# A change to a kernel

A Trainium2 kernel in Tile. Each change is traced through the code before it is run; then its result is given, and at the end why.

## The inputs

From the reference program:

~~~python
D_MODEL = 1024
BATCH = 1
SEQ = 256
DEPTH = 4
N_MIXERS = 3
N_CONV_LAYERS = (DEPTH + 2) // 3
N_DIL_LAYERS = (DEPTH + 1) // 3
N_RWKV_LAYERS = DEPTH // 3
CONV_WIDTH = 31
DIL_GROUPS = ((128, 1), (512, 4), (2048, 16))
DIL_HEADS = 16
DIL_HEAD_DIM = D_MODEL // DIL_HEADS
REL_BUCKETS = 32
REL_MAX_DIST = 2048
RWKV_HEAD = 64
RWKV_HEADS = D_MODEL // RWKV_HEAD
DECAY_LORA = 64
ICLR_LORA = 64
GATE_LORA = 128
RWKV_GN_EPS = 64e-5
MEM_LEN = 256
XATTN_HEADS = 4
XATTN_HEAD_DIM = D_MODEL // XATTN_HEADS
D_FF = 4 * D_MODEL
DEEPNORM_ALPHA = (2 * DEPTH) ** 0.25
DEEPNORM_BETA = (8 * DEPTH) ** -0.25
LN_EPS = 1e-5
kernel_name = "hybrid_conv_dilattn_rwkv7_deepnorm"
F32 = jnp.float32
~~~

The reference program's inputs, by name, type and shape:

~~~text
x: float32 [1, 256, 1024]
mem: float32 [1, 256, 1024]
rel_bias: float32 [32, 16]
a_w_in: float32 [2, 1024, 2048]
a_b_in: float32 [2, 2048]
a_dw: float32 [2, 31, 1024]
a_dw_b: float32 [2, 1024]
a_ln_g: float32 [2, 1024]
a_ln_b: float32 [2, 1024]
a_w_out: float32 [2, 1024, 1024]
a_b_out: float32 [2, 1024]
b_w_qkv: float32 [1, 1024, 9216]
b_w_out: float32 [1, 1024, 1024]
c_mu: float32 [1, 6, 1024]
c_w_rkv: float32 [1, 3, 1024, 1024]
c_w0: float32 [1, 1024]
c_w1: float32 [1, 1024, 64]
c_w2: float32 [1, 64, 1024]
c_a0: float32 [1, 1024]
c_a1: float32 [1, 1024, 64]
c_a2: float32 [1, 64, 1024]
c_g1: float32 [1, 1024, 128]
c_g2: float32 [1, 128, 1024]
c_k_k: float32 [1, 1024]
c_k_a: float32 [1, 1024]
c_r_k: float32 [1, 16, 64]
c_lnx_g: float32 [1, 1024]
c_lnx_b: float32 [1, 1024]
c_w_out: float32 [1, 1024, 1024]
x_w_q: float32 [4, 1024, 1024]
x_w_kv: float32 [4, 1024, 2048]
x_w_out: float32 [4, 1024, 1024]
m_w1: float32 [4, 1024, 4096]
m_w2: float32 [4, 4096, 1024]
ln_g: float32 [4, 3, 1024]
ln_b: float32 [4, 3, 1024]
~~~

## The kernel

This version passes the check below. Parts that the changes do not touch are left out, as marked.

~~~python
import math
from contextlib import ExitStack
import numpy as np
import concourse.bass as bass
import concourse.tile as tile
from concourse import mybir
from concourse._compat import with_exitstack
F32 = mybir.dt.float32
F32R = mybir.dt.float32r
I32 = mybir.dt.int32
AF = mybir.ActivationFunctionType
OP = mybir.AluOpType
AX = mybir.AxisListType
PSUM = bass.MemoryType.PSUM
P = 128
D = 1024
S = 256
KC = D // P
NT = S // P
DEPTH = 4
CW = 31
TAPS_PE = ((0, 0, 0, 8), (0, 10, 14, 14))
TAPS_SB = ((0, 0, 0, 0), (0, 0, 1, 1))
XH = 4
XE = 256
DFF = 4096
ALPHA = (2 * DEPTH) ** 0.25
LN_EPS = 1e-5
DIL = ((128, 1), (512, 4), (2048, 16))
DH = 16
DE = D // DH
BUCKETS = 32
REL_MAX = 2048
TW = 384
BIG = 1e30
RN = 64
GN_EPS = 64e-5
C0 = math.exp(-0.5)
RATIO = 4
SKEW = 3
TAIL = 2
FU = 3
LOP = 0
HB = 5
def bcast(ap, n=P):
    return bass.AP(tensor=ap.tensor, offset=ap.offset, ap=[[0, n]] + [list(x) for x in ap.ap])
def turns(work):
    work = list(work)
    while work:
        for g in list(work):
            try:
                next(g)
            except StopIteration:
                work.remove(g)
            else:
                yield
def weave(main, side=None, ratio=1):
    n = 0
    for _ in main:
        n += 1
        if side is not None and n % ratio == 0:
            next(side, None)
    for _ in side or ():
        pass
class Trunk:
    def __init__(self, ctx, tc, t):
        self.tc, self.nc, self.t = tc, tc.nc, t
        pool = lambda name, bufs, **kw: ctx.enter_context(tc.tile_pool(name=name, bufs=bufs, **kw))
        self.cst = pool("cst", 1)
        self.wp = pool("wp", 9)
        self.sb = pool("sb", 1)
        self.sm = pool("sm", 3)
        self.ps = pool("ps", 1, space=PSUM)
        self.dr = pool("dr", 1, space=bass.MemoryType.DRAM)
        nc = self.nc
        self.lo_eng = nc.vector
        ident = self.cst.tile([P, P], F32, name="ident")
        nc.gpsimd.memset(ident, 0.0)
        nc.gpsimd.affine_select(out=ident, in_=ident, compare_op=OP.not_equal, fill=1.0, base=0,
                                pattern=[[-1, P]], channel_multiplier=1)
        self.ident = ident
        ones = self.cst.tile([P, P], F32, name="ones")
        nc.vector.memset(ones, 1.0)
        self.ones = ones
        onesr = self.cst.tile([1, P], F32R, name="onesr")
        nc.scalar.copy(out=onesr, in_=ones[:1, :])
        self.onesr = onesr
        self.x = [self.cst.tile([P, D], F32, name=f"x{i}") for i in range(NT)]
        self.n = 0
    def A(self):
        return self.ps.tile([P, 512], F32, name="psA", tag="A", bufs=4)
    def B(self):
        return self.ps.tile([P, 512], F32, name="psB", tag="B", bufs=2)
    def T(self):
        return self.ps.tile([P, 512], F32, name="psT", tag="T", bufs=2)
    def g2(self, dt=F32):
        return self.sb.tile([P, 512], dt, name="g2", tag="g2", bufs=9)
    def xt(self):
        h = self.sb.tile([P, KC, S], F32R, name="xth", tag="xth", bufs=2)
        l = self.sb.tile([P, KC, S], F32R, name="xtl", tag="xtl", bufs=2)
        return h, l
    def chunk(self, src, shape, rows=P):
        nc = self.nc
        f = self.wp.tile([P, 1024], F32, name="ws", bufs=3)
        h = self.wp.tile([P, 1024], F32R, name="wh")
        l = self.wp.tile([P, 1024], F32R, name="wl")
        view = lambda a: a if shape is None else a.rearrange("p (a b) -> p a b", a=shape[0])
        nc.sync.dma_start(view(f)[:rows], src)
        nc.scalar.copy(out=h[:rows], in_=f[:rows])
        self.n += 1
        eng = nc.gpsimd if LOP and self.n % LOP == 0 else self.lo_eng
        eng.tensor_tensor(l[:rows], f[:rows], h.bitcast(F32)[:rows], op=OP.subtract)
        return view(h), view(l)
    def rows(self, w, k):
        return self.chunk(w[k * P:(k + 1) * P, :], None)
    def colunit(self, w, c0):
        return [self.chunk(w[q * 512:(q + 1) * 512, c0:c0 + 256].rearrange("(k p) n -> p k n", p=P), (4, 256))
                for q in range(2)]
    def split(self, hi, lo, src):
        self.nc.scalar.copy(out=hi, in_=src)
        self.nc.vector.tensor_tensor(lo, src, hi.bitcast(F32), op=OP.subtract)
    def gemm_tok(self, xt, t, ws, ps, k0=0, first=True, last=True):
        nc = self.nc
        xh, xl = xt
        n = len(ws)
        every = tuple(range(len(ps)))
        steps = [(k, every) for k in range(n)]
        if last:
            steps = steps[:-TAIL] + [(k, (j,)) for j in every for k in range(n - TAIL, n)]
        for k, js in steps:
            hi, lo = ws[k]
            a, b = xh[:, k0 + k, t * P:(t + 1) * P], xl[:, k0 + k, t * P:(t + 1) * P]
            for i, (l, r) in enumerate(((a, hi), (a, lo), (b, hi))):
                for j in js:
                    nc.tensor.matmul(ps[j], l, r[:, j * 512:(j + 1) * 512],
                                     start=first and k == 0 and i == 0, stop=last and k == n - 1 and i == 2)
    def gemm_feat(self, xt, unit, ps, toks=slice(0, S)):
        nc = self.nc
        xh, xl = xt[0][:, :, toks], xt[1][:, :, toks]
        for c in range(2):
            for k in range(KC):
                hi, lo = unit[k // 4]
                a, b = hi[:, k % 4, c * P:(c + 1) * P], lo[:, k % 4, c * P:(c + 1) * P]
                for i, (l, r) in enumerate(((a, xh[:, k, :]), (a, xl[:, k, :]), (b, xh[:, k, :]))):
                    nc.tensor.matmul(ps[:, c * S + toks.start:c * S + toks.stop], l, r, start=k == 0 and i == 0,
                                     stop=k == KC - 1 and i == 2)
    def gemm_unit(self, xt, unit, ps):
        nc = self.nc
        xh, xl = xt
        for m in range(2):
            for k in range(KC):
                hi, lo = unit[k // 4]
                a, b = xh[:, k, m * P:(m + 1) * P], xl[:, k, m * P:(m + 1) * P]
                for i, (l, r) in enumerate(((a, hi), (a, lo), (b, hi))):
                    nc.tensor.matmul(ps[:, m * 256:(m + 1) * 256], l, r[:, k % 4, :],
                                     start=k == 0 and i == 0, stop=k == KC - 1 and i == 2)
    def first_units(self, xt, t, units):
# ... lines 158 to 160 left out
        for n, unit in enumerate(units):
# ... lines 162 to 164 left out
            for k in range(KC):
                hi, lo = unit[k // 4]
                a, b = xh[:, k, t * P:(t + 1) * P], xl[:, k, t * P:(t + 1) * P]
                for i, (l, r) in enumerate(((a, hi), (a, lo), (b, hi))):
                    nc.tensor.matmul(out[-1][:, o], l, r[:, k % 4, :], start=k == 0 and i == 0,
                                     stop=k == KC - 1 and i == 2)
        return out
    def transposes(self, src4):
        pt = self.T()
        for i, b in enumerate(src4):
            self.pe_last = self.nc.tensor.transpose(pt[:, i * P:(i + 1) * P], b, self.ident).ins
        return pt
    def to_xt(self, xt, src, t):
        xh, xl = xt
        for q in range(2):
            pt = self.transposes([src[:, (4 * q + i) * P:(4 * q + i + 1) * P] for i in range(4)])
            self.split(xh[:, 4 * q:4 * q + 4, t * P:(t + 1) * P], xl[:, 4 * q:4 * q + 4, t * P:(t + 1) * P],
                       pt.rearrange("p (a b) -> p a b", a=4))
    def rsqrt(self, out, var, eps, n, pool=None):
        v = self.nc.vector
        pool = pool or self.sm
        a = pool.tile([P, n], F32, name="rs_a", tag=f"rs_a{n}")
        i = pool.tile([P, n], I32, name="rs_i", tag=f"rs_i{n}")
        s = pool.tile([P, n], F32, name="rs_s", tag=f"rs_s{n}")
# ... lines 189 to 191 left out
        if n == 1:
            v.tensor_scalar(a, var, eps, -0.5, op0=OP.add, op1=OP.mult)
            for _ in range(3):
                v.tensor_scalar(s, out, out, a, op0=OP.mult, op1=OP.mult)
                v.tensor_scalar(out, s, 1.5, out, op0=OP.add, op1=OP.mult)
            return
        v.tensor_scalar(a, a, -0.5, None, op0=OP.mult)
        for _ in range(3):
# ... lines 200 to 202 left out
    def load_gb(self, layer, which):
        g = self.sb.tile([P, D], F32, name="lng", tag="lng", bufs=1)
        b = self.sb.tile([P, D], F32, name="lnb", tag="lnb", bufs=1)
        self.nc.sync.dma_start(g, bcast(self.t["ln_g"][layer, which]))
        self.nc.sync.dma_start(b, bcast(self.t["ln_b"][layer, which]))
        return g, b
    def norm(self, t, ps, gb, xt):
        nc, v, x = self.nc, self.nc.vector, self.x[t]
        g, b = gb
        st = self.sm.tile([P, 2, 6], F32, name="bnst", tag="bnst")
        mv = self.sm.tile([P, 2], F32, name="bnmv", tag="bnmv")
        rs = self.sm.tile([P, 1], F32, name="bnrs", tag="bnrs")
        for j in range(2):
            xs = x[:, j * 512:(j + 1) * 512]
            v.scalar_tensor_tensor(xs, xs, ALPHA, ps[j], op0=OP.mult, op1=OP.add)
            v.bn_stats(st[:, j, :], xs)
        v.bn_aggr(mv, st)
        self.rsqrt(rs, mv[:, 1:2], LN_EPS, 1)
        for j in range(2):
            xs = x[:, j * 512:(j + 1) * 512]
            v.scalar_tensor_tensor(xs, xs, mv[:, 0:1], g[:, j * 512:(j + 1) * 512], op0=OP.subtract, op1=OP.mult)
            v.scalar_tensor_tensor(xs, xs, rs, b[:, j * 512:(j + 1) * 512], op0=OP.mult, op1=OP.add)
        if xt is not None:
            self.to_xt(xt, x, t)
    def project(self, oxt, w, gb, xt, pre=None):
        ws = [self.rows(w, k) for k in range(KC)]
        for t in range(NT):
            ps = [self.A(), self.A()]
            if pre is not None:
                pre(ps)
            self.gemm_tok(oxt, t, ws, ps, first=pre is None)
            self.norm(t, ps, gb, xt)
    def mem_t(self, pool=None, spare=False):
        if spare:
            mt = (self.sb.tile([P, KC, S], F32R, name="mth", tag="kt", bufs=2),
                  self.sb.tile([P, KC, S], F32R, name="mtl", tag="vt", bufs=2))
        elif pool is None:
            mt = self.xt()
        else:
            mt = pool.tile([P, KC, S], F32R, name="mth"), pool.tile([P, KC, S], F32R, name="mtl")
        for m in range(NT):
            mm = self.sb.tile([P, D], F32, name="memrow", tag="lng", bufs=1)
            self.nc.sync.dma_start(mm, self.t["mem"][0, m * P:(m + 1) * P, :])
            self.to_xt(mt, mm, m)
        return mt
    def kv_alloc(self):
        kt = self.sb.tile([P, KC, S], F32, name="kt", tag="kt", bufs=2)
        vt = self.sb.tile([P, NT, D], F32, name="vt", tag="vt", bufs=2)
        return kt, vt
    def kv_unit(self, layer, kv, u, mt):
        kt, vt = kv
        unit = self.colunit(self.t["x_w_kv"][layer], u * 256)
        ps = self.B()
        if u < 4:
            self.gemm_feat(mt, unit, ps)
            self.nc.scalar.copy(out=kt[:, 2 * u:2 * u + 2, :], in_=ps.rearrange("p (a b) -> p a b", a=2))
        else:
            self.gemm_unit(mt, unit, ps)
            self.nc.scalar.copy(out=vt[:, :, (u - 4) * 256:(u - 3) * 256], in_=ps.rearrange("p (a b) -> p a b", a=2))
    def xattn(self, layer, kv, xt, xt_out):
        nc, v, t_ = self.nc, self.nc.vector, self.t
        kt, vt = kv
        gb = self.load_gb(layer, 1)
        sc = XE ** -0.5
        oxt = self.xt()
        v3 = lambda a: a.rearrange("p (a b) -> p a b", a=2)
        qs, pts = {}, {}
        def query(h, unit):
            ps = self.B()
            self.gemm_feat(xt, unit, ps)
            q = qs[h] = self.g2()
            nc.scalar.copy(out=q, in_=ps)
        def scores(h):
            q = v3(qs.pop(h))
            sp = self.A()
            for t in range(NT):
                for e in range(2):
                    nc.tensor.matmul(sp[:, t * S:(t + 1) * S], q[:, e, t * P:(t + 1) * P], kt[:, 2 * h + e, :],
                                     start=e == 0, stop=e == 1)
            mx = self.sm.tile([P, 2], F32, name="mx", tag="mx")
            den = self.sm.tile([P, 2], F32, name="den", tag="den")
            v.tensor_reduce(out=mx, in_=v3(sp), axis=AX.X, op=OP.max)
            v.tensor_scalar(mx, mx, -sc, None, op0=OP.mult)
            p_ = self.g2()
            for t in range(NT):
                o = slice(t * S, (t + 1) * S)
# ... lines 289 to 294 left out
        def values(h):
            p_ = pts.pop(h)
            pt = self.transposes([p_[:, (2 * t + m) * P:(2 * t + m + 1) * P] for m in range(NT) for t in range(NT)])
            pT = v3(self.g2())
            nc.scalar.copy(out=pT, in_=v3(pt))
            op = self.B()
            for c in range(2):
                for m in range(NT):
                    nc.tensor.matmul(op[:, c * S:(c + 1) * S], vt[:, m, (2 * h + c) * P:(2 * h + c + 1) * P],
                                     pT[:, m, :], start=m == 0, stop=m == 1)
            self.split(oxt[0][:, 2 * h:2 * h + 2, :], oxt[1][:, 2 * h:2 * h + 2, :], v3(op))
        w = t_["x_w_q"][layer]
        units = [self.colunit(w, h * 256) for h in range(FU)]
        for h in range(FU):
            qs[h] = self.g2()
        for t in range(NT):
            for i, ps in enumerate(self.first_units(xt, t, units)):
                n = min(2, FU - 2 * i)
                q = self.g2()
                nc.scalar.copy(out=q[:, :n * 256], in_=ps[:, :n * 256])
                pt = self.transposes([q[:, c * P:(c + 1) * P] for c in range(2 * n)])
                for h in range(n):
                    v.tensor_copy(v3(qs[2 * i + h])[:, :, t * P:(t + 1) * P], v3(pt[:, h * 256:(h + 1) * 256]))
        for h in range(FU, XH):
            query(h, self.colunit(w, h * 256))
        scores(0)
# ... lines 321 to 326 left out
        values(3)
        self.project(oxt, t_["x_w_out"][layer], gb, xt_out)
    def mlp(self, layer, xt, xt_out):
        nc, t_ = self.nc, self.t
        gb = self.load_gb(layer, 2)
        ctx = ExitStack()
        mp = ctx.enter_context(self.tc.tile_pool(name="mp", bufs=1))
        w1, w2 = t_["m_w1"][layer], t_["m_w2"][layer]
        NU = DFF // 256
        hs, ws = {}, {}
        def hidden(u):
            hs[u] = mp.tile([P, 2, S], F32R, name="hth", bufs=HB), mp.tile([P, 2, S], F32R, name="htl", bufs=HB)
            return hs[u]
        def up(u):
            ps = self.B()
            self.gemm_feat(xt, self.colunit(w1, u * 256), ps)
            r = self.g2()
            nc.scalar.activation(r, ps, AF.Relu)
            nc.scalar.activation(r, r, AF.Square)
            self.split(*hidden(u), r.rearrange("p (a b) -> p a b", a=2))
        def down(u, t):
            if u not in ws:
                ws[u] = [self.rows(w2, 2 * u + i) for i in range(2)]
            self.gemm_tok(hs[u], t, ws[u], acc[t], first=u == 0, last=u == NU - 1)
        units = [self.colunit(w1, u * 256) for u in range(FU)]
        h01 = [hidden(u) for u in range(FU)]
        for t in range(NT):
            for i, ps in enumerate(self.first_units(xt, t, units)):
                n = min(2, FU - 2 * i)
                r = self.g2()
                nc.scalar.activation(r[:, :n * 256], ps[:, :n * 256], AF.Relu)
                nc.scalar.activation(r[:, :n * 256], r[:, :n * 256], AF.Square)
                pt = self.transposes([r[:, c * P:(c + 1) * P] for c in range(2 * n)])
                for u in range(n):
                    self.split(*(a[:, :, t * P:(t + 1) * P] for a in h01[2 * i + u]),
                               pt[:, u * 256:(u + 1) * 256].rearrange("p (a b) -> p a b", a=2))
        acc = [[self.A(), self.A()] for _ in range(NT)]
        up(FU)
        for u in range(NU - SKEW):
            for t in range(NT):
                down(u, t)
            if u + FU + 1 < NU:
                up(u + FU + 1)
        for u in range(NU - SKEW + FU + 1, NU):
            up(u)
        for t in range(NT):
            for u in range(NU - SKEW, NU):
                down(u, t)
            self.norm(t, acc[t], gb, xt_out)
        ctx.close()
    def conv_cols(self, j, cp):
        nc, t_ = self.nc, self.t
        cols = cp.tile([P, 3, P], F32, name="ccols", tag="ccols", bufs=1)
        pt = self.T()
        dw = t_["a_dw"][j].rearrange("w (c p) -> (w c) p", p=P)
        for q in range(3):
            raw = cp.tile([P, P], F32, name="craw", tag="craw", bufs=1)
# ... lines 384 to 396 left out
    def conv(self, layer, j, xt, xt_out, fill):
# ... lines 398 to 400 left out
        cp = ctx.enter_context(self.tc.tile_pool(name="cp", bufs=1))
        dwc, oth = self.conv_cols(j, cp)
        w = t_["a_w_in"][j]
        LP = CW - 1
        xtok = [cp.tile([P, D], F32, name=f"cxtok{t}") for t in range(NT)]
        st = [cp.tile([P, 4, 6], F32, name=f"cst{t}") for t in range(NT)]
        def glu(u):
# ... lines 408 to 417 left out
            hp = cp.tile([P, 2, LP + S], F32, name="chp", tag="chp", bufs=4)
# ... lines 419 to 423 left out
        def taps_off(u, hp):
            n = TAPS_PE[j][u]
            acc = self.A() if n or not TAPS_SB[j][u] else None
            for c in range(2):
# ... lines 428 to 431 left out
                for k in range(n):
                    m = cp.tile([P, S], F32, name="cprod", bufs=3)
# ... lines 434 to 471 left out
        for t in range(NT):
            mv = self.sm.tile([P, 2], F32, name="cmv", tag="bnmv")
            rs = self.sm.tile([P, 1], F32, name="crs", tag="bnrs")
# ... lines 475 to 488 left out
        def pre(ps):
            for i, r in enumerate((boh[:1], bol[:1])):
                for n in range(2):
                    nc.tensor.matmul(ps[n], self.onesr, r[:, n * 512:(n + 1) * 512], start=i == 0, stop=False)
        self.project(oxt, t_["a_w_out"][j], gb, xt_out, pre=pre)
        ctx.close()
    def dil_table(self, pool):
        nc, t_ = self.nc, self.t
        G = len(DIL)
        rb = pool.tile([BUCKETS + 1, DH], F32, name="relb", bufs=1)
        nc.vector.memset(rb, 1.0)
        nc.sync.dma_start(rb[:BUCKETS, :], t_["rel_bias"])
        oh = self.sb.tile([P, G, TW], F32, name="onehot", tag="kt", bufs=2)
        nc.sync.dma_start(oh[:BUCKETS + 1], t_["rel_onehot"])
        tab = self.dr.tile([G, DH, TW], F32, name="reltab")
# ... lines 504 to 510 left out
    def dilated(self, layer, j, xt, xt_out):
        nc, v, t_ = self.nc, self.nc.vector, self.t
        G = len(DIL)
        gb = self.load_gb(layer, 0)
        ctx = ExitStack()
        dp = ctx.enter_context(self.tc.tile_pool(name="dp", bufs=1))
        tab = self.dil_table(dp)
        w = t_["b_w_qkv"][j]
        hks = self.sb.tile([P, 2, 4, S], F32, name="hks", tag="kt", bufs=2)
        sbs = self.sb.tile([P, 2, 1024], F32, name="sbs", tag="vt", bufs=2)
        qk, vv, pr, pts = {}, {}, {}, {}
        oxt = self.xt()
        def qk_unit(hp, g, c):
            c0 = (g * 3 + c) * D + hp * P
            hi, lo = self.chunk(w[:, c0:c0 + P].rearrange("(k p) n -> p k n", p=P), (KC, P))
            ps = self.B()[:, :S]
            for k in range(KC):
                for i, (l, r) in enumerate(((hi, xt[0]), (hi, xt[1]), (lo, xt[0]))):
                    nc.tensor.matmul(ps, l[:, k, :], r[:, k, :], start=k == 0 and i == 0, stop=k == KC - 1 and i == 2)
            o = qk[hp, g, c] = dp.tile([P, S], F32, name="qk", bufs=12)
            if c == 0:
                nc.scalar.mul(out=o, in_=ps, mul=DE ** -0.5)
            else:
                nc.scalar.copy(out=o, in_=ps)
        def v_unit(hq, g):
            u = self.colunit(w, (g * 3 + 2) * D + hq * 256)
            ps = self.B()
            self.gemm_unit(xt, u, ps)
            o = vv[hq, g] = dp.tile([P, NT, 256], F32, name="vv", bufs=5)
            nc.scalar.copy(out=o, in_=ps.rearrange("p (a b) -> p a b", a=2))
        def rev(hk, g0, n, top, w_):
            a = hk[:, g0:g0 + n, top:top + 1]
            return bass.AP(tensor=a.tensor, offset=a.offset,
                           ap=[list(a.ap[0]), [S, n], [-1, w_]])
        def softmax(sv, parts, n):
            mx = None
            o = 0
            for ps, bi, k in parts:
                m2 = self.sm.tile([P, 1], F32, name="dmx", tag="dmx", bufs=4)
                v.tensor_tensor_reduce(out=sv[:, o:o + k], in0=ps, in1=bi, scale=1.0,
                                       scalar=-3e38 if mx is None else mx, op0=OP.add, op1=OP.max, accum_out=m2)
                mx, o = m2, o + k
            den = self.sm.tile([P, 1], F32, name="dden", tag="dden", bufs=4)
            nm = self.sm.tile([P, 1], F32, name="dnm", tag="dnm", bufs=4)
# ... lines 555 to 558 left out
        def scores(h):
# ... lines 560 to 562 left out
            hk = hks[:, h % 2]
            nc.sync.dma_start(hk[:, :G, :], bass.AP(tensor=tab.tensor, offset=tab.offset + h * TW,
                                                    ap=[[1, P], [DH * TW, G], [1, S]]))
            s1 = [self.A(), self.A()]
            s0 = self.B()
            for g in range(G):
                nc.tensor.matmul(s1[g // 2][:, (g % 2) * S:(g % 2 + 1) * S], q[g][r, P:], k[g][r, :], start=True, stop=True)
            for g in range(G):
                nc.tensor.matmul(s0[:, g * P:(g + 1) * P], q[g][r, :P], k[g][r, :P], start=True, stop=True)
            p1 = sbs[:, h % 2, :G * S]
            p0 = self.g2()
            softmax(p1, [(s1[0], rev(hk, 0, 2, S - 1, S), 2 * S), (s1[1][:, :S], rev(hk, 2, 1, S - 1, S), S)], G * S)
            softmax(p0, [(s0[:, :G * P], rev(hk, 0, G, P - 1, P), G * P)], G * P)
            pr[h] = p0, p1
        def flip(h):
            p0, p1 = pr.pop(h)
            pts[h] = []
            for g in range(G):
                tp = self.T()
                for i, b in enumerate((p0[:, g * P:(g + 1) * P], p1[:, g * S:g * S + P], p1[:, g * S + P:(g + 1) * S])):
                    nc.tensor.transpose(tp[:, i * P:(i + 1) * P], b, self.ident)
                pt = self.g2()
                (nc.scalar.copy if g % 2 else v.tensor_copy)(out=pt[:, :3 * P], in_=tp[:, :3 * P])
                pts[h].append(pt)
        def values(hp):
            op = self.B()
            for g in range(G):
                for m, o, i in ((0, slice(0, S), slice(0, S)), (1, slice(P, S), slice(S, S + P))):
                    for h in (2 * hp, 2 * hp + 1):
                        ro = DE * (h % 2)
                        hl = h % 4
                        nc.tensor.matmul(op[ro:ro + DE, o], vv[h // 4, g][:, m, hl * DE:(hl + 1) * DE],
                                         pts[h][g][:, i], start=g == 0 and m == 0, stop=g == G - 1 and m == 1)
            self.split(oxt[0][:, hp, :], oxt[1][:, hp, :], op[:, :S])
        def units(hp):
            if hp < DH // 2:
                for g in range(G):
                    if hp % 2 == 0:
                        v_unit(hp // 2, g)
                        yield
                    for c in range(2):
                        qk_unit(hp, g, c)
                        yield
        for _ in units(0):
            pass
        for hp in range(DH // 2):
            nx = units(hp + 1)
            scores(2 * hp)
            if hp:
                flip(2 * hp - 1)
            next(nx, None)
            if hp:
                values(hp - 1)
            next(nx, None)
            scores(2 * hp + 1)
            next(nx, None)
            flip(2 * hp)
            for _ in nx:
                pass
        flip(DH - 1)
        values(DH // 2 - 1)
        self.project(oxt, t_["b_w_out"][j], gb, xt_out)
        ctx.close()
    def slab(self, i, shape, dt=F32, name="slab"):
        f = self.wp.tile([P, 1024], dt, name=name, tag=("wh", "wl")[i])
        names = "abcd"[:len(shape)]
        return f.rearrange(f"p ({' '.join(names)}) -> p {' '.join(names)}", **dict(zip(names, shape)))
    def rwkv(self, layer, j, xt, xt_out):
        nc, v, t_ = self.nc, self.nc.vector, self.t
        NH = 4
        HN = RN
        top = ExitStack()
        rp = top.enter_context(self.tc.tile_pool(name="rp", bufs=1))
        raw = self.g2()
        for i, nm in enumerate(("c_k_k", "c_k_a", "c_w0", "c_a0")):
            nc.sync.dma_start(raw[8 * i:8 * i + 8, :P], t_[nm][j].rearrange("(c p) -> c p", p=P))
        nc.sync.dma_start(raw[32:40, :P], t_["c_r_k"][j].rearrange("(c h) n -> c (h n)", c=KC))
        nc.sync.dma_start(raw[40:88, :P], t_["c_mu"][j].rearrange("m (c p) -> (m c) p", p=P))
        cps = self.T()
        nc.tensor.transpose(cps[:, :88], raw[:88, :P], self.ident[:88, :88])
        cols = rp.tile([P, 96], F32, name="rcols")
        nc.vector.tensor_copy(cols[:, :88], cps[:, :88])
        v.tensor_scalar(cols[:, 88:96], cols[:, 8:16], -1.0, 1.0, op0=OP.mult, op1=OP.add)
        col = lambda kind, c: cols[:, kind * 8 + c:kind * 8 + c + 1]
        KKc, KAc, W0c, A0c, RKc, MU, KA1 = 0, 1, 2, 3, 4, 5, 11
        msk = rp.tile([P, 2, P], F32, name="rmsk")
        nc.sync.dma_start(msk, t_["rwkv_masks"][:, :2])
        lmk = self.slab(1, (8, P), name="rlmk")
        nc.sync.dma_start(lmk[:, :7], t_["rwkv_masks"][:, 2:])
        sel = rp.tile([P, 2, NH], F32, name="rsel")
        nc.sync.dma_start(sel, t_["rwkv_sel"])
        L1 = self.slab(0, (KC, P), name="rl1")
        G1 = self.slab(0, (KC, P), name="rg1")
        nc.sync.dma_start(L1[:, :, :64], t_["c_w1"][j].rearrange("(k p) n -> p k n", p=P))
        nc.sync.dma_start(L1[:, :, 64:], t_["c_a1"][j].rearrange("(k p) n -> p k n", p=P))
        nc.sync.dma_start(G1, t_["c_g1"][j].rearrange("(k p) n -> p k n", p=P))
        L2 = self.slab(0, (D,), name="rl2")
        G2 = self.slab(0, (D,), name="rg2")
        nc.sync.dma_start(L2[:64, :], t_["c_w2"][j])
        nc.sync.dma_start(L2[64:, :], t_["c_a2"][j])
        nc.sync.dma_start(G2, t_["c_g2"][j])
        XF = [self.slab(1, (4, S), name="rxf") for _ in range(2)]
        XX = [self.slab(1, (4, S), name="rxx") for _ in range(2)]
        for c in range(KC):
            f, d = XF[c // 4][:, c % 4, :], XX[c // 4][:, c % 4, :]
            v.tensor_tensor(f, xt[0].bitcast(F32)[:, c, :], xt[1].bitcast(F32)[:, c, :], op=OP.add)
            v.tensor_tensor(d[:, 1:], f[:, :S - 1], f[:, 1:], op=OP.subtract)
            v.tensor_scalar(d[:, :1], f[:, :1], -1.0, None, op0=OP.mult)
        def mix(m, c):
            o = self.g2()[:, :S]
            v.scalar_tensor_tensor(o, XX[c // 4][:, c % 4, :], col(MU + m, c), XF[c // 4][:, c % 4, :],
                                   op0=OP.mult, op1=OP.add)
            return o
        XK, XR = self.xt(), self.xt()
        XV = (self.sb.tile([P, KC, S], F32R, name="xvh", tag="kt", bufs=2),
              self.sb.tile([P, KC, S], F32R, name="xvl", tag="vt", bufs=2))
        def mixes(m, dst):
            for c in range(KC):
                self.split(dst[0][:, c, :], dst[1][:, c, :], mix(m, c))
        mixes(1, XK)
        lps = self.B()
        gps = self.B()
        for c in range(KC):
            nc.tensor.matmul(lps[:64, :S], L1[:, c, :64], mix(3, c), start=c == 0, stop=c == KC - 1)
        H = rp.tile([P, S], F32, name="rH")
        nc.scalar.activation(H[:64, :], lps[:64, :S], AF.Tanh)
        aps = self.T()
        for c in range(KC):
            nc.tensor.matmul(aps[64:, :S], L1[:, c, 64:], mix(4, c), start=c == 0, stop=c == KC - 1)
        nc.scalar.copy(out=H[64:, :], in_=aps[64:, :S])
        for c in range(KC):
            nc.tensor.matmul(gps[:, :S], G1[:, c, :], mix(5, c), start=c == 0, stop=c == KC - 1)
        hg = rp.tile([P, S], F32, name="rhg")
        nc.scalar.activation(hg, gps[:, :S], AF.Sigmoid)
        mixes(0, XR)
        mixes(2, XV)
        w = t_["c_w_rkv"][j]
        ysb = [self.sb.tile([P, D], F32, name=f"rys{i}", tag=("lng", "lnb")[i], bufs=1) for i in range(NT)]
        q_ = {}
        v3 = lambda a: a.rearrange("p (a b) -> p a b", b=P)
        def unit(hq):
            st = q_[hq] = {}
            c0 = 2 * hq
            uk = self.colunit(w[1], hq * 256)
            psk = self.B()
            self.gemm_feat(XK, uk, psk)
            yield
            psw, psa = self.T(), self.T()
            sg, a = self.g2(), self.g2()
            for c in range(2):
                o = slice(c * S, (c + 1) * S)
                f = slice((c0 + c) * P, (c0 + c + 1) * P)
                nc.tensor.matmul(psw[:, o], L2[:64, f], H[:64, :], start=True, stop=True)
                nc.tensor.matmul(psa[:, o], L2[64:, f], H[64:, :], start=True, stop=True)
                nc.scalar.activation(sg[:, o], psw[:, o], AF.Sigmoid, bias=col(W0c, c0 + c))
                nc.scalar.activation(a[:, o], psa[:, o], AF.Sigmoid, bias=col(A0c, c0 + c))
            cs = rp.tile([P, 4, P + 1], F32, name="rcs", bufs=1)
            nc.gpsimd.memset(cs[:, :, :1], 0.0)
# ... lines 721 to 723 left out
            cr = self.sm.tile([P, 2, 4], F32, name="rcr", tag="rcr")
            v.tensor_scalar(cr[:, 0, :], cs[:, :, 64], C0, None, op0=OP.mult)
            v.tensor_scalar(cr[:, 1, :], cs[:, :, 64], -C0, None, op0=OP.mult)
            ep = rp.tile([P, 4, P + 1], F32, name="rep", bufs=1)
            em = rp.tile([P, 4, P + 1], F32, name="rem", bufs=1)
# ... lines 729 to 731 left out
            ssc = self.sm.tile([P, 2], F32, name="rssc", tag="rssc")
            for c in range(2):
                v.tensor_tensor(ssc[:, c:c + 1], ep[:, 2 * c, P:], em[:, 2 * c + 1, :1], op=OP.mult)
            yield
            kk, sq, k2 = self.g2(), self.g2(), self.g2()
            for c in range(2):
                o = slice(c * S, (c + 1) * S)
# ... lines 739 to 742 left out
            AR = self.slab(0, (4, 2, P), name="rar")
            BK = self.slab(1, (2, 4, P), name="rbk")
# ... lines 745 to 750 left out
            psr = self.B()
            self.gemm_feat(XR, ur, psr)
            v.tensor_tensor(AR[:, :, 1, :], v3(psr), ep[:, :, 1:], op=OP.mult)
            yield
            rk = self.g2()
            for c in range(2):
                o = slice(c * S, (c + 1) * S)
                v.scalar_tensor_tensor(rk[:, o], psr[:, o], col(RKc, c0 + c), k2[:, o], op0=OP.mult, op1=OP.mult)
            pss = self.T()
            for i, src in enumerate((sq, rk)):
                for t in range(NT):
                    for c in range(2):
# ... lines 763 to 765 left out
            rb = rp.tile([P, 16], F32, name="rrb", bufs=2)
# ... lines 767 to 771 left out
            psv = self.B()
            self.gemm_unit(XV, uv, psv)
            vv = rp.tile([P, NT, 256], F32, name="rvv", bufs=2)
            nc.scalar.copy(out=vv, in_=psv.rearrange("p (a b) -> p a b", a=2))
            yield
            ptk = self.transposes([BK[:, i, 2 * c, :] for i in range(2) for c in range(2)])
            tok = rp.tile([P, 2, 256], F32, name="rtok", bufs=1)
            v.tensor_tensor(tok[:, 0].rearrange("p (h n) -> p h n", n=HN),
                            ptk[:, :256].rearrange("p (h n) -> p h n", n=HN),
                            rb[:, :NH].unsqueeze(2).to_broadcast([P, NH, HN]), op=OP.mult)
            nc.scalar.copy(out=tok[:, 1], in_=ptk[:, 256:])
            st.update(AR=AR, BK=BK, rb=rb, vv=vv, tok=tok, ssc=ssc)
        def solve(hq, t):
            st = q_[hq]
            AR, BK, rb = st["AR"], st["BK"], st["rb"]
            W = self.sb.tile([P, NH, 2, 2, P], F32, name="rW", tag=("kt", "vt")[t], bufs=2)
            nc.gpsimd.memset(W[64:, :, :, :, :64].rearrange("p a b c d -> p (a b c) d"), 0.0)
# ... lines 789 to 802 left out
            LT = W[:, :, 0, 0, :]
            Z = v3(self.g2())
# ... lines 805 to 808 left out
            X = v3(self.g2())
            nc.scalar.copy(out=X, in_=v3(self.transposes([Z[:, h, :] for h in range(NH)])))
            for m in range(3, 9):
# ... lines 812 to 815 left out
                Y = v3(self.g2())
# ... lines 817 to 819 left out
                if m == 8:
                    for h in range(NH):
                        nc.tensor.matmul(dp[:, h, :], Y[:, h, :], Z[:, h, :], start=True, stop=True)
                    v.tensor_tensor(Z, Z, dp, op=OP.add)
                    break
                for h in range(NH):
                    nc.tensor.matmul(dp[:, h, :], Z[:, h, :], Y[:, h, :], start=True, stop=True)
                v.tensor_tensor(X, X, dp, op=OP.add)
                yield
                nc.scalar.copy(out=Z, in_=v3(self.transposes([X[:, h, :] for h in range(NH)])))
            st["W", t], st["Z", t] = W, Z
        def apply(hq, t):
            st = q_[hq]
            AR, vv, tok, rb = st["AR"], st["vv"], st["tok"], st["rb"]
            W, Z = st["W", t], st["Z", t]
            lg = rp.tile([P, 2, 256], F32, name="rlnx", bufs=1)
            for i, nm in enumerate(("c_lnx_g", "c_lnx_b")):
                nc.sync.dma_start(lg[:, i], bcast(t_[nm][j, hq * 256:(hq + 1) * 256]))
            h4 = lambda a: a.rearrange("p (h n) -> p h n", n=HN)
            ru = self.A()
            rs = self.g2()
            V = h4(vv[:, t])
            S1 = st.get("S1")
            rows = lambda hl: slice(HN * (hl % 2), HN * (hl % 2) + HN)
            def acc(out, terms, first=True, more=False):
                for n, (l, r) in enumerate(terms):
                    nc.tensor.matmul(out, l, r, start=first and n == 0, stop=not more and n == len(terms) - 1)
            def with_state(out, ar, terms):
                for c in range(2):
                    for hl in (2 * c, 2 * c + 1):
                        acc(out[:, hl * HN:(hl + 1) * HN], terms(hl), first=t == 0 or hl == 2 * c, more=t == 1)
                    if t:
                        nc.tensor.matmul(out[:, c * P:(c + 1) * P], AR[:, 2 * c + t, ar, :], S1[:, c, :],
                                         start=False, stop=True)
            R, U = h4(ru[:, :256]), h4(ru[:, 256:])
            Rs, Us = h4(rs[:, :256]), h4(rs[:, 256:])
            with_state(ru[:, :256], 0, lambda hl: [(W[:, hl, 1, 0, :], V[:, hl, :])])
            nc.scalar.copy(out=Rs, in_=R)
            yield
            for hl in range(NH):
                acc(U[:, hl, :], [(Z[:, hl, :], Rs[:, hl, :])])
            nc.scalar.copy(out=Us, in_=U)
            yield
            yg = self.A()
            Y = h4(yg[:, :256])
            with_state(yg[:, :256], 1, lambda hl: [(W[:, hl, 1, 1, :], V[:, hl, :]), (W[:, hl, 0, 1, :], Us[:, hl, :])])
            if t == 0:
                sp = self.T()[:, :2 * HN].rearrange("p (c n) -> p c n", c=2)
# ... lines 868 to 870 left out
                S1 = st["S1"] = rp.tile([P, 2, P], F32, name="rS1", bufs=2)
                nc.gpsimd.memset(S1, 0.0)
                for hl in range(NH):
                    c, r = hl // 2, rows(hl)
                    v.tensor_scalar(S1[r, c, r], sp[r, c, :], st["ssc"][r, c:c + 1], None, op0=OP.mult)
            yield
            gp = self.B()
            nc.tensor.matmul(gp[:, :256], hg[:, t * P:(t + 1) * P], G2[:, hq * 256:(hq + 1) * 256], start=True, stop=True)
            s4 = self.sm.tile([P, NH], F32, name="rs4", tag="rs4")
            r4 = self.sm.tile([P, NH], F32, name="rr4", tag="rr4")
            yc, t2 = self.g2()[:, :256], self.g2()[:, :256]
            bc = lambda a: a.unsqueeze(2).to_broadcast([P, NH, HN])
            v.tensor_reduce(out=s4, in_=Y, axis=AX.X, op=OP.add)
            v.tensor_scalar(s4, s4, -1.0 / HN, None, op0=OP.mult)
# ... lines 885 to 887 left out
            v.tensor_scalar(s4, s4, 1.0 / HN, None, op0=OP.mult)
            self.rsqrt(r4, s4, GN_EPS, NH)
            v.tensor_tensor(h4(yc), h4(yc), bc(r4), op=OP.mult)
            v.tensor_tensor(yc, yc, lg[:, 0], op=OP.mult)
            v.tensor_tensor(yc, yc, lg[:, 1], op=OP.add)
            v.tensor_tensor(h4(t2), V, bc(rb[:, 8 + t * NH:8 + (t + 1) * NH]), op=OP.mult)
            v.tensor_tensor(yc, yc, t2, op=OP.add)
            v.tensor_tensor(ysb[t][:, hq * 256:(hq + 1) * 256], yc, gp[:, :256], op=OP.mult)
        def chain(hq):
            yield from turns([solve(hq, t) for t in range(NT)])
            for t in range(NT):
                yield from apply(hq, t)
        weave(unit(0))
        for hq in range(4):
            weave(chain(hq), unit(hq + 1) if hq < 3 else None, RATIO)
        oxt = self.xt()
        for t in range(NT):
            self.to_xt(oxt, ysb[t], t)
        gb = self.load_gb(layer, 0)
        self.project(oxt, t_["c_w_out"][j], gb, xt_out)
        top.close()
def buckets(d):
    n = np.maximum(d, 0)
    ex = BUCKETS // 2
    nf = np.maximum(n, 1).astype(np.float32)
    large = ex + (np.log(nf / np.float32(ex)) / np.float32(math.log(REL_MAX / ex)) * (BUCKETS - ex)).astype(np.int32)
    return np.where(n < ex, n, np.minimum(large, BUCKETS - 1))
def consts():
    oh = np.zeros((BUCKETS + 1, len(DIL), TW), np.float32)
    d = np.arange(TW) - (P - 1)
    b = buckets(d)
    for g, (win, dil) in enumerate(DIL):
        ok = (d >= 0) & (d <= win) & (d % dil == 0)
        oh[b[ok], g, np.nonzero(ok)[0]] = 1.0
        oh[BUCKETS, g, ~ok] = -BIG
    p, f = np.arange(P)[:, None], np.arange(P)[None, :]
    mk = np.zeros((P, 9, P), np.float32)
    mk[:, 0] = p < f
    mk[:, 1] = p <= f
    mk[:, 2] = (p // 2 == f // 2) & (p % 2 == 0) & (f % 2 == 1)
    for i in range(6):
        b = 2 << i
        mk[:, 3 + i] = (p // (2 * b) == f // (2 * b)) & (p // b % 2 == 1) & (f // b % 2 == 0)
    sel = np.zeros((P, 2, 4), np.float32)
    for c in range(2):
        sel[:RN, c, 2 * c] = 1.0
        sel[RN:, c, 2 * c + 1] = 1.0
    return {"rel_onehot": oh, "rwkv_masks": mk, "rwkv_sel": sel}
@with_exitstack
def tile_trunk(ctx: ExitStack, tc: tile.TileContext, t: dict, out: bass.AP, stop: int = 99, layers=tuple(range(DEPTH))):
    nc = tc.nc
    k = Trunk(ctx, tc, t)
    for i in range(NT):
        nc.sync.dma_start(k.x[i], t["x"][0, i * P:(i + 1) * P, :])
    xt = k.xt()
    for i in range(NT):
        k.to_xt(xt, k.x[i], i)
    n = 0
    kv = {}
    done = False
    fill = []
    def memory(ls, spare):
        mt = k.mem_t(spare=spare)
        for l in ls:
            kv[l] = k.kv_alloc()
        return [lambda l=l, u=u: k.kv_unit(l, kv[l], u, mt) for l in ls for u in range(8)]
    for layer in layers:
        if layer % 3 == 0 and not fill:
            fill = memory((0, 1) if layer == 0 else (layer,), layer > 0)
        for part in ("mix", "xattn", "mlp"):
            if n >= stop:
                break
            n += 1
            last = layer == DEPTH - 1 and part == "mlp"
            xo = None if last else k.xt()
            if part == "mix" and layer % 3 == 0:
                k.conv(layer, layer // 3, xt, xo, fill)
                fill = []
            elif part == "mix" and layer % 3 == 1:
                k.dilated(layer, layer // 3, xt, xo)
            elif part == "mix":
                k.rwkv(layer, layer // 3, xt, xo)
            elif part == "xattn":
                if layer not in kv:
                    with tc.tile_pool(name="kvp", bufs=1) as kvp:
                        mt = k.mem_t(kvp)
                        kv[layer] = k.kv_alloc()
                        for u in range(8):
                            k.kv_unit(layer, kv[layer], u, mt)
                k.xattn(layer, kv[layer], xt, xo)
            else:
                if layer == 2:
                    fill = memory((3,), True)
                k.mlp(layer, xt, xo)
                if fill:
                    for _ in range(2):
                        fill.pop(0)()
            xt = xo
    for i in range(NT):
        nc.sync.dma_start(out[0, i * P:(i + 1) * P, :], k.x[i])
_INS = ["x", "mem", "rel_bias", "a_w_in", "a_b_in", "a_dw", "a_dw_b", "a_ln_g", "a_ln_b", "a_w_out", "a_b_out",
        "b_w_qkv", "b_w_out", "c_mu", "c_w_rkv", "c_w0", "c_w1", "c_w2", "c_a0", "c_a1", "c_a2", "c_g1", "c_g2",
        "c_k_k", "c_k_a", "c_r_k", "c_lnx_g", "c_lnx_b", "c_w_out",
        "x_w_q", "x_w_kv", "x_w_out", "m_w1", "m_w2", "ln_g", "ln_b"]
_OUTS = [((1, S, D), "float32")]
def kernel(**inputs):
    import concourse.bacc as _bacc
    from concourse.bass_utils import run_bass_kernel_spmd as _run
    nc = _bacc.Bacc("TRN2", target_bir_lowering=False, num_devices=1)
    arrays, t = {}, {}
    data = {name: inputs[name] for name in _INS}
    data.update(consts())
    for name, a in data.items():
        a = np.ascontiguousarray(a)
        arrays[f"in_{name}_dram"] = a
        t[name] = nc.dram_tensor(f"in_{name}_dram", a.shape, mybir.dt.from_np(a.dtype), kind="ExternalInput").ap()
    outs = [nc.dram_tensor(f"out_{i}_dram", shape, mybir.dt.from_np(np.dtype(dtype)), kind="ExternalOutput").ap()
            for i, (shape, dtype) in enumerate(_OUTS)]
    with tile.TileContext(nc) as tc:
        tile_trunk(tc, t, outs[0])
    r = _run(nc, [arrays], core_ids=[0])
    got = tuple(r.results[0][f"out_{i}_dram"] for i in range(len(_OUTS)))
    return got[0]
~~~

## The check

Each version is built for the chip and then run in the instruction-level simulator with its race detector on. The run must end, and the outputs must be finite and agree with the reference within bounds. A version can fail by a data race, a semaphore race, a deadlock, NaN or inf, wrong values, a read of memory that it has not written, or a refusal by the build. The simulator fills memory that was never written with NaN and refuses most reads of bytes that still belong to an earlier tile. Tile gives a tile its slot at its first write; tiles of one tag take their slots in the order in which the code first writes them, while other ready work may be reordered; a deadlock over slots is found when the kernel is built.

## Change 1, to the kernel above

~~~diff
--- before.py
+++ after.py
@@ -1,3 +1,4 @@
+import itertools
 import math
 from contextlib import ExitStack
 import numpy as np
@@ -37,9 +38,10 @@
 GN_EPS = 64e-5
 C0 = math.exp(-0.5)
 RATIO = 4
+FILLS = (2, 2, 0)
 SKEW = 3
 TAIL = 2
-FU = 3
+FU = 4
 LOP = 0
 HB = 5
 def bcast(ap, n=P):
@@ -249,16 +251,21 @@
         kt = self.sb.tile([P, KC, S], F32, name="kt", tag="kt", bufs=2)
         vt = self.sb.tile([P, NT, D], F32, name="vt", tag="vt", bufs=2)
         return kt, vt
-    def kv_unit(self, layer, kv, u, mt):
-        kt, vt = kv
+    def kv_unit(self, layer, kv, u, mt, stage=None):
         unit = self.colunit(self.t["x_w_kv"][layer], u * 256)
         ps = self.B()
-        if u < 4:
-            self.gemm_feat(mt, unit, ps)
-            self.nc.scalar.copy(out=kt[:, 2 * u:2 * u + 2, :], in_=ps.rearrange("p (a b) -> p a b", a=2))
+        (self.gemm_feat if u < 4 else self.gemm_unit)(mt, unit, ps)
+        if stage is not None:
+            o = self.g2()
+            self.nc.scalar.copy(out=o, in_=ps)
+            self.nc.sync.dma_start(stage[u], o)
         else:
-            self.gemm_unit(mt, unit, ps)
-            self.nc.scalar.copy(out=vt[:, :, (u - 4) * 256:(u - 3) * 256], in_=ps.rearrange("p (a b) -> p a b", a=2))
+            self.nc.scalar.copy(out=self.kv_part(kv, u), in_=ps.rearrange("p (a b) -> p a b", a=2))
+    def kv_part(self, kv, u):
+        return kv[0][:, 2 * u:2 * u + 2, :] if u < 4 else kv[1][:, :, (u - 4) * 256:(u - 3) * 256]
+    def kv_load(self, kv, us, stage):
+        for u in us:
+            self.nc.sync.dma_start(self.kv_part(kv, u), stage[u].rearrange("p (a b) -> p a b", a=2))
     def xattn(self, layer, kv, xt, xt_out):
         nc, v, t_ = self.nc, self.nc.vector, self.t
         kt, vt = kv
@@ -627,7 +634,7 @@
         f = self.wp.tile([P, 1024], dt, name=name, tag=("wh", "wl")[i])
         names = "abcd"[:len(shape)]
         return f.rearrange(f"p ({' '.join(names)}) -> p {' '.join(names)}", **dict(zip(names, shape)))
-    def rwkv(self, layer, j, xt, xt_out):
+    def rwkv(self, layer, j, xt, xt_out, fill):
         nc, v, t_ = self.nc, self.nc.vector, self.t
         NH = 4
         HN = RN
@@ -680,6 +687,9 @@
             for c in range(KC):
                 self.split(dst[0][:, c, :], dst[1][:, c, :], mix(m, c))
         mixes(1, XK)
+        fills = iter(fill)
+        fill_ = lambda n: [f() for f in itertools.islice(fills, n)]
+        fill_(FILLS[0])
         lps = self.B()
         gps = self.B()
         for c in range(KC):
@@ -694,8 +704,10 @@
             nc.tensor.matmul(gps[:, :S], G1[:, c, :], mix(5, c), start=c == 0, stop=c == KC - 1)
         hg = rp.tile([P, S], F32, name="rhg")
         nc.scalar.activation(hg, gps[:, :S], AF.Sigmoid)
+        fill_(FILLS[1])
         mixes(0, XR)
         mixes(2, XV)
+        fill_(FILLS[2])
         w = t_["c_w_rkv"][j]
         ysb = [self.sb.tile([P, D], F32, name=f"rys{i}", tag=("lng", "lnb")[i], bufs=1) for i in range(NT)]
         q_ = {}
@@ -906,6 +918,7 @@
         gb = self.load_gb(layer, 0)
         self.project(oxt, t_["c_w_out"][j], gb, xt_out)
         top.close()
+        fill_(8)
 def buckets(d):
     n = np.maximum(d, 0)
     ex = BUCKETS // 2
@@ -951,9 +964,20 @@
         for l in ls:
             kv[l] = k.kv_alloc()
         return [lambda l=l, u=u: k.kv_unit(l, kv[l], u, mt) for l in ls for u in range(8)]
-    for layer in layers:
+    def staged(l):
+        mt = k.mem_t(spare=True)
+        st = k.dr.tile([8, P, 512], F32, name="kvst")
+        def last(us):
+            kv[l] = k.kv_alloc()
+            k.kv_load(kv[l], [u for u in range(8) if u not in us], st)
+            for u in us:
+                k.kv_unit(l, kv[l], u, mt)
+        return [lambda u=u: k.kv_unit(l, None, u, mt, st) for u in range(8)] + [lambda: last(())]
+    for i, layer in enumerate(layers):
         if layer % 3 == 0 and not fill:
             fill = memory((0, 1) if layer == 0 else (layer,), layer > 0)
+        elif layer % 3 == 2 and not fill:
+            fill = staged(layer)
         for part in ("mix", "xattn", "mlp"):
             if n >= stop:
                 break
@@ -966,7 +990,8 @@
             elif part == "mix" and layer % 3 == 1:
                 k.dilated(layer, layer // 3, xt, xo)
             elif part == "mix":
-                k.rwkv(layer, layer // 3, xt, xo)
+                k.rwkv(layer, layer // 3, xt, xo, fill)
+                fill = []
             elif part == "xattn":
                 if layer not in kv:
                     with tc.tile_pool(name="kvp", bufs=1) as kvp:
@@ -976,12 +1001,14 @@
                             k.kv_unit(layer, kv[layer], u, mt)
                 k.xattn(layer, kv[layer], xt, xo)
             else:
-                if layer == 2:
+                nx = layers[i + 1] if i + 1 < len(layers) else None
+                if nx == 3:
                     fill = memory((3,), True)
+                elif nx == 2:
+                    fill = staged(2)
                 k.mlp(layer, xt, xo)
-                if fill:
-                    for _ in range(2):
-                        fill.pop(0)()
+                for _ in range(2 if fill else 0):
+                    fill.pop(0)()
             xt = xo
     for i in range(NT):
         nc.sync.dma_start(out[0, i * P:(i + 1) * P, :], k.x[i])
~~~

### Trace

1. The diff, hunk by hunk.
   - An `itertools` import.
   - `FILLS = (2, 2, 0)` is new, and `FU` goes from 3 to 4: this touches `first_units`, `qs`, `h01`, tags `wh`/`wl`/`g2`/`A`, and `hth`/`htl`.
   - `kv_unit` gains `stage`: the unit goes through a `g2` tile to DRAM. `kv_part` and `kv_load` are new.
   - `rwkv` gains `fill`, with `fill_` calls after `mixes(1, XK)`, after `hg`, after `mixes(2, XV)`, and `fill_(8)` after `top.close()`.
   - `staged` is new: `mem_t(spare=True)` (tags `kt`, `vt`), a DRAM tile `kvst`, and nine callables.
   - The layer loop calls `staged(2)` before the `mlp` of layer 1, and `rwkv` receives the list.

2. `FU = 4` in `mlp`. `units` holds 4 column units of 2 chunks, which is 8 of the 9 `wh` slots and 8 of 9 `wl`. `h01` takes 4 of `HB = 5` hidden tiles, and `up(4)` takes the fifth. At u = 0, `down(0, 0)` and `down(0, 1)` read tile 0, then `up(5)` needs a slot and tile 0's is the one released. At u = 10, `up(15)` is the last. `range(NU - SKEW + FU + 1, NU)` is range(18, 16), so it is empty, and every u from 0 to 15 is made once. The tail reads 13, 14 and 15. This closes on the loop bounds.

3. `FU = 4` in `xattn`. `n = min(2, 4 - 2 * i)` is 2 for both groups, `qs` has 4 `g2` tiles of 9, and `range(FU, XH)` is empty, so all four heads come from the first loop. PSUM use inside `first_units` is on lines left out (158 to 164) and is not guessed at. The printed four-transposes call fills `pt` to 512 columns, one bank.

4. Is the staging layout sound? For u < 4, `ps` holds (c, token), matching `kt[:, 2u:2u+2, :]`. For u >= 4 it holds (m, 256), matching `vt[:, :, ...]`. The reload uses the same `"p (a b) -> p a b", a=2`. The `g2` tile is [P, 512], as is `stage[u]`, and the copy fills it whole. PSUM is evacuated by ScalarE into SBUF before the DMA, as the Trainium skill's PSUM page requires, since DMA has no PSUM route. The load is ordered after the store by Tile's dependence on `kvst`. No fault in the values.

5. Which list reaches `rwkv`? After `conv`, `fill = []`. At layer 0's `mlp`, `nx` is 1, so nothing is made. At layer 1's `mlp`, `nx == 2` gives `staged(2)`: units 0 to 7, then `last(())`. Two are popped after `k.mlp`: units 0 and 1. At layer 2, `not fill` is false, so `staged` is not called again. `rwkv` gets 7 callables: units 2 to 7 and `last`.

6. When does each run? `fill_(2)` after `mixes(1, XK)` runs units 2 and 3. `fill_(2)` after `hg` runs units 4 and 5. `FILLS[2] = 0` runs none. Units 6, 7 and `last` run in `fill_(8)`, after `project`. Units 6 and 7 call `gemm_unit(mt, ...)`, so `mth` and `mtl` stay live through the whole of `rwkv`.

7. Do `mth`/`mtl` get slots at all? Tag `kt` has `bufs=2`. `kv[0]` is done after layer 0, `kv[1]` is last read in layer 1's `xattn`, and `onehot` and `hks` are done with `dilated`. `mth` is written after those in the code, so a slot comes free. The same holds for `mtl` on `vt`. `memrow` shares `lng` with one slot; it precedes `mlp`'s `load_gb` and is freed by its transposes. This stage proceeds.

8. Slots of `kt` inside `rwkv`. `XV` takes `xvh` under `kt` and `xvl` under `vt`, written in `mixes(2, XV)`. Now `kt` holds {`mth`, `xvh`} and `vt` holds {`mtl`, `xvl`}: both tags are full. Then `solve` writes
   `W = self.sb.tile([P, NH, 2, 2, P], F32, name="rW", tag=("kt", "vt")[t], bufs=2)`,
   whose printed first write is the `nc.gpsimd.memset(W[64:, ...])`. W(0, 0) needs a third `kt` slot and W(0, 1) a third `vt` slot.

9. Can `xvh` be released first? Its readers after `mixes(2, XV)` are `self.gemm_unit(XV, uv, psv)` in `unit(0)` to `unit(3)`. `weave(unit(0))` precedes `chain(0)`, but `unit(3)` is woven with `chain(2)`. Might the scheduler advance `unit(3)` past `chain(0)`? Its `psv` is a `B` tile, tag `B` has 2 slots, and `B` tiles are first written in code order. Ahead of it stand `gp` of `apply(0, 0)` and `apply(0, 1)`. A `gp` can be written early, since it needs only `hg` and `G2`, but its slot is released only after
   `v.tensor_tensor(ysb[t][...], yc, gp[:, :256], op=OP.mult)`,
   and `yc` comes from `Y`, which is built from `W[:, hl, 1, 1, :]`. At most two `B` tiles can be held, so `unit(3)`'s `psv` cannot be reached before `apply(0, 0)` ends, and that needs W(0, 0). Not released.

10. Can `mth` be released first? Its last readers, units 6 and 7, also take `self.B()`, behind every `gp` of all four chains, with the same two slots. They therefore come after W(0, 0) has been written and used. Not released either. The cycle: W(0, 0) waits for a `kt` slot; both holders wait on later `B` tiles; those wait for `gp` of `apply(0, 0)`; it waits for W(0, 0). Reordering of ready work cannot break it, because the tag order is fixed.

11. Did the earlier version avoid this? There `kt` held only `xvh`, since `kv[1]` was finished, leaving one slot for successive W tiles. The one new long-lived holder is `mth`, so the count 2 + 1 > 2 arises from this change.

12. Remaining places. The fills' chunks: tag `wl` holds `rlmk`, two `rxf` and two `rxx`, 5 of 9, so two chunks fit. Tag `wh` holds `rl1`, `rg1`, `rl2` and `rg2`, 4 of 9. `lps` and `gps` are written after the first fills' `B` tiles are copied out. `kv_alloc` in `last` is never reached in this order. W has 2048 fp32 per partition, the same 8 KiB as `mth`, so no space question arises.

13. Weighing. The layouts and `FU` counts hold where printed. The slot cycle on `kt`, repeated on `vt` by `mtl` and `xvl`, is certain on every schedule and is met when slots are assigned at build time. The forecast is a deadlock over slots, found by the build at the first `rW` tile of `rwkv`.

Verdict before the run: it deadlocks (chance of passing: 3 in 100).

### Result

The version deadlocked.

~~~text
DeadlockException: Deadlock detected!
Tile rS1_13598 (needed by I-13599, InstMemset from kernel.py::884) is waiting for a slot of tag 'rS1' (without tag= or offset=, a tile's tag is its name) of pool 'rp' (bufs=2); all of that tag's slots are held by rS1_12184, rS1_12891.
Tile rlnx_12224 (needed by I-12225, InstDMACopy from kernel.py::849) is waiting for a slot of tag 'rlnx' (without tag= or offset=, a tile's tag is its name) of pool 'rp' (bufs=1); all of that tag's slots are held by rlnx_12151.
Tile rW_11579 (needed by I-11580, InstMemset from kernel.py::800) is waiting for a slot of tag 'kt' of pool 'sb' (bufs=2); all of that tag's slots are held by mth_8873, xvh_10883.
Tile rW_11590 (needed by I-11591, InstMemset from kernel.py::800) is waiting for a slot of tag 'vt' of pool 'sb' (bufs=2); all of that tag's slots are held by mtl_8874, xvl_10884.
Tile ws_11972 (needed by I-11975, InstDMACopy from kernel.py::110) is waiting for a slot of tag 'ws' (without tag= or offset=, a tile's tag is its name) of pool 'wp' (bufs=3); all of that tag's slots are held by ws_11838, ws_11844, ws_11966.
Tile psA_11680 (needed by I-11681, InstMatmult from kernel.py::806) is waiting for a slot of tag 'A' of pool 'ps' (bufs=4); all of that tag's slots are held by psA_11581, psA_11592, psA_11601, psA_11610.
Tile rcs_13142 (needed by I-13143, InstMemset from kernel.py::732) is waiting for a slot of tag 'rcs' (without tag= or offset=, a tile's tag is its name) of pool 'rp' (bufs=1); all of that tag's slots are held by rcs_12435.
If the tiles on a line above must be live at the same time, raise bufs= for their tag or give some of them another tag.
  line 1033, in kernel: with tile.TileContext(nc) as tc:
~~~

## Trying a fix

Steps 8 to 10 found this: mth_8873 with xvh_10883 fills kt, mtl_8874 with xvl_10884 fills vt, so rW_11579 and rW_11590 wait. Units 6 and 7 must precede the chains; only the last callable may follow. FILLS[2] = 0 is the fault.

~~~diff
--- before.py
+++ after.py
@@ -39,5 +39,5 @@
 C0 = math.exp(-0.5)
 RATIO = 4
-FILLS = (2, 2, 0)
+FILLS = (2, 2)
 SKEW = 3
 TAIL = 2
@@ -708,5 +708,5 @@
         mixes(0, XR)
         mixes(2, XV)
-        fill_(FILLS[2])
+        fill_(max(0, len(fill) - 1 - sum(FILLS)))
         w = t_["c_w_rkv"][j]
         ysb = [self.sb.tile([P, D], F32, name=f"rys{i}", tag=("lng", "lnb")[i], bufs=1) for i in range(NT)]
~~~

With 7 callables the third call runs 7 - 1 - 4 = 2, units 6 and 7, so mth and mtl end before the first rW. A list of 9 gives 4. The allocation and reload stay after project, when xvh and every W can end. The added units take chunks, g2 and B tiles that drain in order. The reload through kvst and the xattn that reads it were beyond the blocked point, so a hidden fault there remains the main risk. Chance of passing: 88 in 100.

The patched version passed the check.

The run confirms that moving units 6 and 7 ahead of the chains clears the cycle and that the `kvst` reload agrees with the reference; the patched version was not run on a chip. It cures the fault and keeps the staging. It gives up running those two units after `project`: the first W tiles now wait for them. "Units 6 and 7 must precede the chains" holds only while `mth` and `mtl` stay on `kt` and `vt`. The 9-callable list was not exercised.

## Why change 1 failed

The deciding rule comes from Tile: a tag's tiles take slots in code order, and a slot frees only after its last reader, however late that reader stands in a list of callables. The kernel before the change had only `XV` on these tags when `solve` began, because `kv[2]` was made after `rwkv`, with its memory tiles in the pool `kvp`. That left one slot of each tag for the W tiles.

On a chip. The build stops while the instructions are being ordered, so no program exists and nothing reaches a chip.

The trace in hindsight. Steps 8 to 10 decided it, and they hold.

Step 3 left the PSUM use of `first_units` open because its lines are left out; `FU = 4` stands unchanged in the patched version, which passes, so in the simulator it closes. The staging layout of step 4 is likewise kept there. Step 6's count, units 6 and 7 late, is exactly what the patched third `fill_` call alters.

To carry over. When a change keeps a tile of a shared tag alive across a later phase, count that tag's tiles from first write to last reader, including readers deferred in a list of callables, against `bufs`, and check whether those readers queue behind the tile that waits.
